# A change to a kernel

A Trainium2 kernel in raw Bass for eight cores. Each change is traced through the code before it is run; then its result is given, and at the end why.

## The reference

~~~python
import jax, jax.numpy as jnp
from jax import lax
import numpy as np
D_MODEL = 2048
BATCH = 16
SEQ = 2048
DEPTH = 2
WIDTH_POOL = D_MODEL // 4
WIDTH_CONV = (3 * D_MODEL) // 8
WIDTH_SGU = D_MODEL - WIDTH_POOL - WIDTH_CONV
POOL_WINDOWS = (2, 4, 8, 16)
N_POOL_GROUPS = len(POOL_WINDOWS)
POOL_GROUP_DIM = WIDTH_POOL // N_POOL_GROUPS
CONV_WIDTH = 31
N_SGU_HEADS = 6
SGU_HEAD_DIM = WIDTH_SGU // N_SGU_HEADS
CHUNK = 128
D_FF = 4 * D_MODEL
IN_WIDTH = WIDTH_POOL + 2 * WIDTH_CONV + 2 * WIDTH_SGU
N_MOD = 6
LN_EPS = 1e-5
ALPHA = (2.0 * DEPTH) ** 0.25
BETA = (8.0 * DEPTH) ** -0.25
MOD_INIT = 0.5
kernel_name = 'hybrid_pool_conv_sgu_deepnorm_block'
def _layer_norm(x, g, b):
    xf = x.astype(jnp.float32)
    mu = jnp.mean(xf, axis=-1, keepdims=True)
    var = jnp.mean(jnp.square(xf - mu), axis=-1, keepdims=True)
    y = (xf - mu) * lax.rsqrt(var + LN_EPS)
    return (y * g.astype(jnp.float32) + b.astype(jnp.float32)).astype(x.dtype)
def _causal_mean_minus_self(a, window):
    S = a.shape[1]
    af = a.astype(jnp.float32)
    cs = jnp.cumsum(af, axis=1)
    lagged = jnp.pad(cs, ((0, 0), (window, 0), (0, 0)))[:, :S]
    count = jnp.minimum(jnp.arange(1, S + 1, dtype=jnp.float32), float(window))
    mean = (cs - lagged) / count[None, :, None]
    return (mean - af).astype(a.dtype)
def _pool_mixer(a, w_grp, ls):
    B, S, _ = a.shape
    a = a.reshape(B, S, N_POOL_GROUPS, POOL_GROUP_DIM)
    pooled = jnp.stack([_causal_mean_minus_self(a[:, :, g], w) for g, w in enumerate(POOL_WINDOWS)], axis=2)
    y = jnp.einsum('bsgc,gcd->bsgd', pooled, w_grp)
    return y.reshape(B, S, WIDTH_POOL) * ls
def _conv_module(val, gate, conv_w, conv_b, ln_g, ln_b):
    h = val * jax.nn.sigmoid(gate)
    h = lax.conv_general_dilated(
        h, conv_w[:, None, :].astype(h.dtype), window_strides=(1,),
        padding=[(CONV_WIDTH - 1, 0)],
        dimension_numbers=('NWC', 'WIO', 'NWC'),
        feature_group_count=WIDTH_CONV) + conv_b
    h = _layer_norm(h, ln_g, ln_b)
    return jax.nn.silu(h)
def _sgu(z, w_s, b_s, ln_g, ln_b):
    z = jax.nn.gelu(z, approximate=False)
    u, v = jnp.split(z, 2, axis=-1)
    v = _layer_norm(v, ln_g, ln_b)
    B, S, _ = v.shape
    n_chunks = S // CHUNK
    v = v.reshape(B, n_chunks, CHUNK, N_SGU_HEADS, SGU_HEAD_DIM)
    mask = jnp.tril(jnp.ones((CHUNK, CHUNK), dtype=w_s.dtype))
    v = jnp.einsum('hts,bnshd->bnthd', w_s * mask, v) + b_s.T[:, :, None]
    return u * v.reshape(B, S, WIDTH_SGU)
def setup_inputs(seed: int = 0) -> dict:
    key = jax.random.key(seed)
    ks = jax.random.split(key, 24)
    f32 = jnp.float32
    nrm = lambda k, shape, s: jax.random.normal(k, shape, f32) * s
    L, D = DEPTH, D_MODEL
    return {
        'x': nrm(ks[0], (BATCH, SEQ, D), 1.0),
        'c': nrm(ks[1], (BATCH, D), 1.0),
        'w_mod': nrm(ks[2], (L, D, N_MOD * D), MOD_INIT * D ** -0.5),
        'b_mod': nrm(ks[3], (L, N_MOD * D), 0.02),
        'w_in': nrm(ks[4], (L, D, IN_WIDTH), D ** -0.5),
        'w_pool': nrm(ks[5], (L, N_POOL_GROUPS, POOL_GROUP_DIM, POOL_GROUP_DIM), POOL_GROUP_DIM ** -0.5),
        'ls_pool': 1.0 + nrm(ks[6], (L, WIDTH_POOL), 0.02),
        'conv_w': nrm(ks[7], (L, CONV_WIDTH, WIDTH_CONV), CONV_WIDTH ** -0.5),
        'conv_b': nrm(ks[8], (L, WIDTH_CONV), 0.02),
        'ln_conv_g': 1.0 + nrm(ks[9], (L, WIDTH_CONV), 0.02),
        'ln_conv_b': nrm(ks[10], (L, WIDTH_CONV), 0.02),
        'w_sgu': nrm(ks[11], (L, N_SGU_HEADS, CHUNK, CHUNK), CHUNK ** -0.5),
        'b_sgu': 1.0 + nrm(ks[12], (L, N_SGU_HEADS, CHUNK), 0.02),
        'ln_sgu_g': 1.0 + nrm(ks[13], (L, WIDTH_SGU), 0.02),
        'ln_sgu_b': nrm(ks[14], (L, WIDTH_SGU), 0.02),
        'w_out': nrm(ks[15], (L, D, D), BETA * D ** -0.5),
        'ln_mix_g': 1.0 + nrm(ks[16], (L, D), 0.02),
        'ln_mix_b': nrm(ks[17], (L, D), 0.02),
        'w_ff1': nrm(ks[18], (L, D, D_FF), D ** -0.5),
        'w_ff2': nrm(ks[19], (L, D_FF, D), BETA * D_FF ** -0.5),
        'ln_ff_g': 1.0 + nrm(ks[20], (L, D), 0.02),
        'ln_ff_b': nrm(ks[21], (L, D), 0.02),
    }
def reference(x, c, w_mod, b_mod, w_in, w_pool, ls_pool, conv_w, conv_b, ln_conv_g, ln_conv_b,
              w_sgu, b_sgu, ln_sgu_g, ln_sgu_b, w_out, ln_mix_g, ln_mix_b,
              w_ff1, w_ff2, ln_ff_g, ln_ff_b):
    c_act = jax.nn.silu(c)
    split_at = [WIDTH_POOL, WIDTH_POOL + WIDTH_CONV, WIDTH_POOL + 2 * WIDTH_CONV]
    for l in range(DEPTH):
        mod = c_act @ w_mod[l] + b_mod[l]
        sh_m, sc_m, g_m, sh_f, sc_f, g_f = [m[:, None, :] for m in jnp.split(mod, N_MOD, axis=-1)]
        h = x * (1.0 + sc_m) + sh_m
        p = h @ w_in[l]
        a, val, gate, z = jnp.split(p, split_at, axis=-1)
        y_pool = _pool_mixer(a, w_pool[l], ls_pool[l])
        y_conv = _conv_module(val, gate, conv_w[l], conv_b[l], ln_conv_g[l], ln_conv_b[l])
        y_sgu = _sgu(z, w_sgu[l], b_sgu[l], ln_sgu_g[l], ln_sgu_b[l])
        y = jnp.concatenate([y_pool, y_conv, y_sgu], axis=-1) @ w_out[l]
        x = _layer_norm(ALPHA * x + g_m * y, ln_mix_g[l], ln_mix_b[l])
        h = x * (1.0 + sc_f) + sh_f
        f = jnp.square(jax.nn.relu(h @ w_ff1[l])) @ w_ff2[l]
        x = _layer_norm(ALPHA * x + g_f * f, ln_ff_g[l], ln_ff_b[l])
    return x
~~~

## The kernel

This version passes the check below. Parts that the changes do not touch are left out, as marked.

~~~python
import numpy as np
import concourse.bass as bass
import concourse.mybir as mybir
from concourse.bass_utils import run_bass_kernel_spmd
from contextlib import ExitStack
F32 = mybir.dt.float32
BF16 = mybir.dt.bfloat16
U8 = mybir.dt.uint8
I32 = mybir.dt.int32
F32R = mybir.dt.float32r
AF = mybir.ActivationFunctionType
ALU = mybir.AluOpType
D = 2048
KC = 16
T = 512
# ... lines 16 to 36 left out
HALO = 16
HW = 64 + HALO
# ... lines 39 to 44 left out
    def __init__(self, space, lo, hi, name=""):
        self.space, self.lo, self.hi, self.name = space, lo, hi, name
# ... lines 47 to 57 left out
class Eng:
    def __init__(self, h, sem, is_pe=False):
        self.h, self.sem, self.is_pe = h, sem, is_pe
        self.known = {}
class K:
    def __init__(self, nc, es):
        self.nc, self.es = nc, es
        self.dry = False
        self.eng = {}
        for name, h in (("pe", nc.tensor), ("act", nc.scalar), ("dve", nc.vector),
                        ("pool", nc.gpsimd), ("sp", nc.sync)):
            self.eng[name] = Eng(h, self.newsem("e_" + name), is_pe=(name == "pe"))
    def newsem(self, name):
        return Sem(self.es.enter_context(self.nc.semaphore(name)))
    def _waits(self, E, reads, writes):
        deps = {}
        def add(tk):
            s, v = tk
            if deps.get(s, 0) < v:
                deps[s] = v
# ... lines 78 to 87 left out
        for s, v in deps.items():
            if s is E.sem and E.is_pe:
# ... lines 90 to 94 left out
    def op(self, eng, fn, reads=(), writes=(), inc=True):
        if self.dry:
            return None
        E = self.eng[eng]
        self._waits(E, reads, writes)
        ins = fn()
        v = E.sem.count + 1
        if inc:
            ins.then_inc(E.sem.h, 1)
            E.sem.count += 1
        for R in reads:
            if R.r.get(E.sem, 0) < v:
                R.r[E.sem] = v
        for R in writes:
            R.w = (E.sem, v)
            R.r = {}
        return ins
    def dma(self, q, out, in_, reads, writes, sem, **kw):
# ... lines 113 to 117 left out
        ins.then_inc(sem.h, 16)
        sem.count += 16
        for R in reads:
            R.r[sem] = sem.count
        for R in writes:
            R.w = (sem, sem.count)
# ... lines 124 to 128 left out
class Buf:
    def __init__(self, arena_ap, lo, nbytes, name):
        self.a, self.lo, self.nbytes, self.name = arena_ap, lo, nbytes, name
        self.reg = Region("sb", lo, lo + nbytes, name)
        self._subs = {}
    def v(self, dt, lo=0, n=None):
        esz = 4 if dt in (F32, I32, F32R) else (2 if dt == BF16 else 1)
        if n is None:
            n = (self.nbytes - lo) // esz
        return self.a[:, self.lo + lo:self.lo + lo + n * esz].bitcast(dt)
    def sub(self, lo, nbytes):
        key = (lo, nbytes)
        if key not in self._subs:
            self._subs[key] = Region("sb", self.lo + lo, self.lo + lo + nbytes, f"{self.name}[{lo}]")
        return self._subs[key]
class Bg:
    def __init__(self, items, s0, s1):
        self.items, self.s0, self.s1, self.done = items, s0, s1, 0
    def pump(self, i):
        want = len(self.items) * (i + 1 - self.s0) / float(self.s1 - self.s0)
        while self.done < len(self.items) and self.done < want:
            self.items[self.done]()
            self.done += 1
    def flush(self):
        while self.done < len(self.items):
            self.items[self.done]()
            self.done += 1
def build_program(npair):
# ... lines 157 to 159 left out
        return nc.dram_tensor(name, shape, dt, kind=kind).ap()
# ... lines 161 to 173 left out
    xp_d = dram("xp", [ntile * 128, KC * T], F32, "Internal")
    hs_d = dram("hs", [12 * 128, T], BF16, "Internal")
    cs_d = dram("cs", [6 * 128, 2 * T], BF16, "Internal")
    Region._all = {}
    es = ExitStack()
    with es:
        k = K(nc, es)
        ARENA = 225088
        arena = es.enter_context(nc.sbuf_tensor("arena", [128, ARENA], U8))[:, :]
        psum = es.enter_context(nc.psum_tensor("ps", [128, 8 * 512], F32))[:, :]
        banks = [psum[:, i * 512:(i + 1) * 512] for i in range(8)]
        bank_r = [Region("ps", i * 2048, (i + 1) * 2048, f"bank{i}") for i in range(8)]
        SUMB, SQB = 6, 7
        st = {}
        def nextbank():
            i = st["rr"] % 6
            st["rr"] += 1
            return banks[i], bank_r[i]
        cur = [0]
        def alloc(name, nbytes):
            lo = (cur[0] + 63) // 64 * 64
            cur[0] = lo + nbytes
            assert cur[0] <= ARENA, (name, cur[0])
# ... lines 197 to 203 stand in the diff
        uo = [U0]
        def ualloc(name, nbytes):
            lo = (uo[0] + 63) // 64 * 64
            uo[0] = lo + nbytes
            assert uo[0] <= U0 + USIZE, (name, uo[0] - U0)
            return Buf(arena, lo, nbytes, name)
        Y = [ualloc("yA", 16384), ualloc("yB", 16384)]
        HG = [ualloc("hgA", 48 * HW * 2), ualloc("hgB", 48 * HW * 2)]
# ... lines 212 to 218 stand in the diff
        ACQ = [alloc("acqA", 2048), alloc("acqB", 2048)]
        SQ = [alloc(f"sq{i}", 2048) for i in range(2)]
        IOTA = Buf(arena, SQ[0].lo, 512, "iota")
        IOTF = Buf(arena, SQ[1].lo, 512, "iotf")
        FT = [alloc(f"ft{i}", 576 * 4) for i in range(2)]
        ONEF = alloc("onef", 512)
        ONEB = alloc("oneb", 256)
        WMT = alloc("wmt", 768 * 2)
        WPB = alloc("wpb", 512 * 2)
        CH = alloc("ch", 768 * 4)
        PP = alloc("pp", NPP * 4)
        DER = alloc("der", 6 * L_ALL * 32 * 4)
        INVC = alloc("invc", 256)
        CW = [Buf(arena, Y[i].lo + 10240, CE * 2, f"cw{i}") for i in range(2)]
        cstore = {}
        VGP = Buf(arena, VGR[0].lo, 2048, "vgp")
        HPP = Buf(arena, HP[0].lo, 2048, "hpp")
        assert VGR[1].lo == VGR[0].lo + 1024 and HP[1].lo == HP[0].lo + 1024
        AHALO = alloc("ahalo", 2 * 64 * 4)
        HHALO = alloc("hhalo", 2 * 48 * 4 * 2)
        SMALL = [alloc(f"small{i}", 128) for i in range(8)]
        SM2 = alloc("sm2", 64)
        C2 = alloc("c2", 128)
        C2B = alloc("c2b", 64)
        BMD = alloc("bmd", NGC * 4)
        CST = alloc("cst", 16)
        ppo = {}
        o = 0
        for nm, n in PPN:
            ppo[nm] = (o, n)
# ... lines 249 to 251 left out
            a = o + l * per + i0
            return PP.v(F32)[:, a:a + n]
        csem = k.newsem("csem")
        NRS = 8
        ringsem = [k.newsem(f"ring{i}") for i in range(NRS)]
        ringsw = [k.newsem(f"ringsw{i}") for i in range(NRS)]
        stsem = [k.newsem(f"wst{i}") for i in range(NRS)]
        cvsem = [k.newsem(f"cv{i}") for i in range(2)]
        cvsw = [k.newsem(f"cvsw{i}") for i in range(2)]
        cvst = [k.newsem(f"cvst{i}") for i in range(2)]
# ... lines 262 to 268 stand in the diff
        cst = CST.v(F32)
        onef, oneb = ONEF.v(F32), ONEB.v(BF16)
        xT = [b_.v(F32).rearrange("p (k t) -> p k t", t=T) for b_ in X]
        hT = [b_.v(BF16).rearrange("p (k t) -> p k t", t=T) for b_ in HT]
        yT = [b_.v(BF16).rearrange("p (k t) -> p k t", t=T) for b_ in Y]
        h1T = [b_.v(BF16).rearrange("p (k t) -> p k t", t=T) for b_ in H1]
        UV = arena[:, U0:U0 + USIZE].bitcast(BF16)
        hg0 = HG[0].lo - U0
        assert HG[1].lo - HG[0].lo == 48 * HW * 2
        hg = UV[:, hg0 // 2:hg0 // 2 + 2 * 48 * HW].rearrange("p (b g t) -> p b g t", b=2, t=HW)
        vln = [b_.v(BF16).rearrange("p (b f) -> p b f", f=768) for b_ in VLN]
        aT = [b_.v(F32) for b_ in AT]
        ft = [b_.v(F32) for b_ in FT]
        a8s = [v.rearrange("q (p s) -> q p s", s=72) for v in aT]
        f8s = [v.rearrange("q (p s) -> q p s", s=72) for v in ft]
        sq = [b_.v(F32) for b_ in SQ]
        acc, acq = [b_.v(F32) for b_ in ACC], [b_.v(F32) for b_ in ACQ]
# ... lines 286 to 288 left out
        ahalo = AHALO.v(F32).rearrange("p (b g t) -> p b g t", b=2, t=16)
        hhalo = HHALO.v(BF16).rearrange("p (b g t) -> p b g t", b=2, t=4)
        invc = INVC.v(F32)
# ... lines 292 to 294 left out
        def xr(b, kc):
            return X[b].sub(kc * 2048, 2048)
        def hr(b, kc):
            return HT[b].sub(kc * 1024, 1024)
        def yr(b, kc):
            return Y[b].sub(kc * 1024, 1024)
# ... lines 301 to 304 left out
        SHM, S1M, GMA, SHF, S1F, GFA = range(6)
# ... lines 306 to 311 left out
        def dr(kind, g):
            if (kind, g) not in dreg:
                n = len(dreg)
                dreg[(kind, g)] = Region("dram", n, n + 1, f"{kind}{g}")
            return dreg[(kind, g)]
# ... lines 317 to 327 left out
        def ring_fill():
            if k.dry:
                return
            while ring["issued"] < len(order):
                kind, g = order[ring["issued"]]
# ... lines 333 to 336 left out
                lo = min(spots, key=lambda a: ring["last"].get(a, -1))
# ... lines 338 to 349 left out
                else:
# ... lines 351 to 358 left out
                    else:
                        k.dma("sp", buf.v(BF16), b_d[rows, :], [dr(kind, g)], [buf.reg], ringsem[s])
# ... lines 361 to 363 left out
        def w_get(kind, g):
# ... lines 365 to 373 left out
            if i in ring["st"]:
                out, kind_, g_, s = ring["st"].pop(i)
                k.dma("sp", out, buf.v(BF16), [buf.reg], [dr(kind_, g_)], stsem[s])
# ... lines 377 to 385 left out
        def mm16(wv, e0, wreg, rhs, rregs, bank, bankr, ks=range(KC)):
# ... lines 387 to 392 left out
        def setup():
            for buf, src in ((C2, c2_d), (BMD, bmod_d), (PP, pp_d)):
                k.dma("sp", buf.v(F32), src, [], [buf.reg], csem)
# ... lines 396 to 476 left out
        def x_load(ph, b, q):
            r0 = (b * npair + ph[2]) * 128
            src, rr = xsrc(ph, b, q)
            k.dma("sp", X[b].v(F32, q * 8192, 2048), src[r0:r0 + 128, q * 2048:(q + 1) * 2048],
                  rr, [xr(b, q * 4 + j) for j in range(4)], x0sem[b * 4 + q])
        def x_park(ph, b, q):
            r0 = (b * npair + ph[2]) * 128
            last = ph[0] == "F" and ph[1] == L_ALL - 1
            k.dma("act", (y_d if last else xp_d)[r0:r0 + 128, q * 2048:(q + 1) * 2048], X[b].v(F32, q * 8192, 2048),
                  [xr(b, q * 4 + j) for j in range(4)],
                  [dr("y" if last else "xp", (b * npair + ph[2]) * 4 + q)], psem[b * 4 + q])
        def h_op(b, l, msc, msh, kc, src, srcr, eng="act"):
            rr = [srcr, derr(msc, l, kc), derr(msh, l, kc)]
# ... lines 490 to 497 left out
        def h_items(b, l, msc, msh):
            return [lambda kc=kc: h_op(b, l, msc, msh, kc, xT[b][:, kc, :], xr(b, kc)) for kc in range(KC)]
        def hstream_items(ph):
            seq = [(b, kc) for b in range(2) for kc in range(KC)]
            msc, msh = (S1M, SHM) if ph[0] == "M" else (S1F, SHF)
            def ld(i):
                b, kc = seq[i]
                r0 = (b * npair + ph[2]) * 128
                src, rr = xsrc(ph, b, kc // 4)
                k.dma("sp", ft[i % 2][:, 0:T], src[r0:r0 + 128, kc * T:(kc + 1) * T],
                      rr, [FT[i % 2].reg], xsem[i % 2])
            def use(i):
                b, kc = seq[i]
                h_op(b, ph[1], msc, msh, kc, ft[i % 2][:, 0:T], FT[i % 2].reg)
# ... lines 512 to 514 left out
        def ln_stats_items(b, nfeat, ec, fp):
            inv = 1.0 / nfeat
            def sa():
                k.op("pe", lambda: nc.tensor.matmul(banks[SUMB], lhsT=onef, rhs=acc[b], start=True, stop=True),
                     [ONEF.reg, ACC[b].reg], [bank_r[SUMB]])
                k.op("pe", lambda: nc.tensor.matmul(banks[SQB], lhsT=onef, rhs=acq[b], start=True, stop=True),
                     [ONEF.reg, ACQ[b].reg], [bank_r[SQB]])
            def sb():
                k.op("act", lambda: nc.scalar.activation(out=acc[b], in_=banks[SUMB], func=AF.Square, scale=inv),
                     [bank_r[SUMB]], [ACC[b].reg])
            def sc():
                k.op("dve", lambda: nc.vector.scalar_tensor_tensor(
                    out=acc[b], in0=banks[SQB], scalar=inv, in1=acc[b], op0=ALU.mult, op1=ALU.subtract),
                    [bank_r[SQB], ACC[b].reg], [ACC[b].reg])
                k.op("act", lambda: nc.scalar.activation(out=acc[b], in_=acc[b], func=AF.Sqrt,
# ... lines 530 to 564 stand in the diff
                op0=ALU.mult, op1=ALU.add), [bankr, xr(b, oc), derr(gm, l, oc)], [xr(b, oc)])
            if not stat:
                return
            if oc == 0:
                k.op("act", lambda: nc.scalar.activation(out=acq[b], in_=xT[b][:, 0, :], func=AF.Square),
                     [xr(b, 0)], [ACQ[b].reg])
                return
            k.op("act", lambda: nc.scalar.activation(out=sq[i], in_=xT[b][:, oc, :], func=AF.Square),
                 [xr(b, oc)], [SQ[i].reg])
            p0, r0 = (xT[b][:, 0, :], xr(b, 0)) if oc == 1 else (acc[b], ACC[b].reg)
            k.op("pool", lambda: nc.gpsimd.tensor_tensor(out=acc[b], in0=p0, in1=xT[b][:, oc, :], op=ALU.add),
                 [r0, xr(b, oc)], [ACC[b].reg])
            k.op("pool", lambda: nc.gpsimd.tensor_tensor(out=acq[b], in0=acq[b], in1=sq[i], op=ALU.add),
                 [ACQ[b].reg, SQ[i].reg], [ACQ[b].reg])
        def phase(pi_):
            kind, l, p = phases[pi_]
            first = p == 0
            prev = phases[pi_ - 1] if pi_ else None
            nxt = phases[pi_ + 1] if pi_ + 1 < len(phases) else None
            ticks, att, bgs = [], {}, []
            def at(t, fn):
                att.setdefault(t, []).append(fn)
            hold = {}
            def shared(key, kind, g, begin, end, body):
                if begin:
                    hold[key] = w_get(kind, g)
                if k.dry:
# ... lines 592 to 594 left out
                if end:
                    w_free(w)
            def in_chunk(b, unit, half, evict, begin, end):
                def body(w):
                    bank, bankr = nextbank()
                    mm16(w[1].v(BF16), half * 2048, w[1].reg, lambda kc: hT[b][:, kc, :],
                         lambda kc: hr(b, kc), bank, bankr)
                    evict(bank, bankr)
                shared("in", "w", l * NU + unit, begin, end, body)
            def ev_gate(b, c):
                def f(bank, bankr):
# ... lines 606 to 622 stand in the diff
                      hs_d[r0:r0 + 128, :].rearrange("q (g s) -> q g s", s=64),
                      [dr("hs", b * 6 + c)], [hgr(b, c)], hrsem[b * 6 + c])
            def hg_halo():
# ... lines 626 to 634 stand in the diff
                k.op("dve", lambda: nc.vector.tensor_copy(
                    out=hg[:, b, g, 0:16].rearrange("q g (j t) -> q g j t", t=4)[:, :, :, 1:4],
                    in_=hg[:, b, g, HW - 16:HW].rearrange("q g (j t) -> q g j t", t=4)[:, :, :, 0:3]),
# ... lines 638 to 644 stand in the diff
                cnt = fetched.get(("c", g), 0)
                fetched[("c", g)] = cnt + 1
                if k.dry:
                    return
                buf, i = CW[u % 2], u % 2
                rows = slice(g * 128, (g + 1) * 128)
                if cnt <= need_of("c", g):
                    k.dma("pool", buf.v(BF16), wcv_d[rows, :], [], [buf.reg], cvsw[i], max_dma_last_dim=8192)
                else:
                    k.dma("sp", buf.v(BF16), wcvb_d[rows, :], [dr("c", g)], [buf.reg], cvsem[i])
                cstore[u] = cnt == need_of("c", g)
            def conv(u):
                if k.dry:
# ... lines 658 to 661 left out
                if cstore[u]:
                    g = l * NCV + u
                    k.dma("sp", wcvb_d[g * 128:(g + 1) * 128, :], wv, [cw.reg], [dr("c", g)], cvst[u % 2])
                bank, bankr = nextbank()
                for gi in range(4):
                    g = u * 4 + gi
                    for d in range(5):
                        e0 = (gi * 5 + d) * 128
                        k.op("pe", lambda gi=gi, g=g, d=d, e0=e0: nc.tensor.matmul(
                            bank[:, gi * 128:(gi + 1) * 128], lhsT=wv[:, e0:e0 + 128],
                            rhs=hg[:, :, g, HALO - 4 * d:HW - 4 * d], start=(d == 0), stop=(d == 4)),
                            [cw.reg, hgr(0, c), hgr(1, c)], [bankr], inc=(gi == 3 and d == 4))
                i = u % 2
                k.op("dve", lambda: nc.vector.tensor_tensor(
                    out=CO[i].v(BF16).rearrange("q (g t) -> q g t", t=128),
                    in0=bank.rearrange("q (g t) -> q g t", t=128),
                    in1=ppv("cb", l, u * 4, 4).unsqueeze(2).to_broadcast([128, 4, 128]), op=ALU.add),
                    [bankr, PP.reg], [CO[i].reg])
            def cs_store(u):
                c, i = u // 2, u % 2
                k.dma("sp", cs_d[c * 128:(c + 1) * 128, i * 512:(i + 1) * 512], CO[i].v(BF16),
                      [CO[i].reg], [dr("cs", u)], cwsem[i])
            def yc_load(b, c):
                k.dma("sp", yT[b][:, 4 + c, :].rearrange("q (p s) -> q p s", s=64),
                      cs_d[c * 128:(c + 1) * 128, :].rearrange(
                          "(p c) (g b s) -> (c g) p b s", p=8, g=8, b=2)[:, :, b, :],
                      [dr("cs", 2 * c), dr("cs", 2 * c + 1)], [yr(b, 4 + c)], crsem[b * 6 + c])
            def csb(b, c):
                o = (SQ, AT)[b][c % 2]
                return o.v(BF16, (c // 2 % 2) * 1024, 512), o.sub((c // 2 % 2) * 1024, 1024)
            def csq(b, c):
                v, vr = csb(b, c)
                k.op("act", lambda: nc.scalar.activation(out=v, in_=yT[b][:, 4 + c, :], func=AF.Square),
                     [yr(b, 4 + c)], [vr])
            def cstats(b, c):
                v, vr = csb(b, c)
                k.op("pe", lambda: nc.tensor.matmul(banks[SUMB], lhsT=oneb, rhs=yT[b][:, 4 + c, :],
                                                   start=(c == 0), stop=(c == 5)),
                     [ONEB.reg, yr(b, 4 + c)], [bank_r[SUMB]], inc=(c == 5))
                k.op("pe", lambda: nc.tensor.matmul(banks[SQB], lhsT=oneb, rhs=v, start=(c == 0), stop=(c == 5)),
# ... lines 702 to 709 stand in the diff
                    o = cnb(b, c)
                    ov = o.v(F32, 0, T)
# ... lines 712 to 719 stand in the diff
                    o = cnb(b, c)
                    k.op("act", lambda c=c, o=o: nc.scalar.activation(
                        out=yT[b][:, 4 + c, :], in_=o.v(F32, 0, T), func=AF.Silu,
# ... lines 723 to 777 stand in the diff
                bank, bankr = nextbank()
                k.op("pe", lambda: nc.tensor.matmul(bank, lhsT=wpb[:, g, :], rhs=yT[b][:, g, :], start=True,
                                                   stop=True), [WPB.reg, yr(b, g)], [bankr])
                k.op("act", lambda: nc.scalar.activation(
                    out=yT[b][:, g, :], in_=bank, func=AF.Identity, scale=ppv("ls", l, g), bias=0.0),
                    [bankr, PP.reg], [yr(b, g)])
            def vgs(b, tb, i):
                if i == 0:
                    return Y[b].v(F32, 10240 + tb * 1024, 256), Y[b].sub(10240 + tb * 1024, 1024)
                if i == 1:
                    return HG[b].v(F32, tb * 1024, 256), HG[b].sub(tb * 1024, 1024)
                return VGR[b].v(F32), VGR[b].reg
            def zv(b, tb, i):
                def body(w):
                    wv = w[1].v(BF16)
                    bank, bankr = nextbank()
                    for kc in range(KC):
                        k.op("pe", lambda kc=kc: nc.tensor.matmul(
                            bank[:, 0:256], lhsT=hT[b][:, kc, tb:T:4],
                            rhs=wv[:, kc * 256:(kc + 1) * 256], start=(kc == 0), stop=(kc == KC - 1)),
                            [w[1].reg, hr(b, kc)], [bankr], inc=(kc == KC - 1))
# ... lines 799 to 860 left out
            def ff1(b, j, begin, end):
                def body(w):
# ... lines 863 to 869 left out
                    k.op("dve", lambda: nc.vector.scalar_tensor_tensor(
                        out=h1T[b][:, j % 32, :], in0=bank, scalar=0.0, in1=ft[f][:, 0:T], op0=ALU.is_gt,
                        op1=ALU.mult), [bankr, FT[f].reg], [h1r(b, j % 32)])
# ... lines 873 to 880 left out
            if kind == "M":
                for c in range(6):
                    for half, ev in ((0, ev_gate), (1, ev_val)):
                        for b in range(2):
                            ticks.append(lambda b=b, c=c, half=half, ev=ev: in_chunk(
                                b, U_GV + c, half, ev(b, c), half == 0 and b == 0, half == 1 and b == 1))
                    for b in range(2):
                        at(4 * c + 3 + b, lambda b=b, c=c: hs_store(b, c))
                        at(4 * c + 6, lambda b=b, c=c: hg_load(b, c))
                        at(4 * c + 9, lambda b=b, c=c: hg_fill(b, c))
                    for j in range(2):
                        at(4 * c + 10 + 2 * j, lambda c=c, j=j: conv(2 * c + j))
                        at(4 * c + 11 + 2 * j, lambda c=c, j=j: cs_store(2 * c + j))
                    for b in range(2):
                        at(4 * c + 14, lambda b=b, c=c: yc_load(b, c))
                for u in range(NCV):
                    at(max(u + 1, 2 * u + 6), lambda u=u: conv_fetch(u))
                at(33, hg_save)
                for g in range(4):
# ... lines 900 to 905 stand in the diff
                        for b in range(2):
                            ticks.append(lambda b=b, tb=tb, i=i: zv(b, tb, i))
                            if i == 2:
                                at(49 + 2 * tb + b, lambda b=b, tb=tb: zfin(b, tb))
                for h in range(0, 6, 2):
                    for b in range(2):
                        for h_ in (h, h + 1):
                            ticks.append(lambda b=b, h=h_: in_chunk(
                                b, U_ZU + h // 2, h % 2, ev_zu(b, h), h % 2 == 0 and b == 0, h % 2 == 1 and b == 1))
                            at(min(67, len(ticks)), lambda b=b, h=h_: sgu(b, h))
# ... lines 916 to 929 stand in the diff
                    bgs.append(Bg(ln_mix_items(0, l), 84, 99))
                else:
                    for oc in range(KC):
                        for b in range(2):
                            ticks.append(lambda b=b, oc=oc: out_chunk(
                                b, oc, oc % 2 == 0 and b == 0, oc % 2 == 1 and b == 1))
                    bgs.append(Bg(hstream_items(nxt), 69, 98))
                assert len(ticks) == 100
                xl = (30, 60)
                own = pi_ == 0
                hg_halo()
            else:
                own = prev == ("M", l, p)
                if own:
                    bgs.append(Bg(ln_mix_items(1, l), 0, 14))
                    for j in range(16):
                        ticks.append(lambda j=j: ff1(0, j, j % 2 == 0, j % 2 == 1))
                for j in range(16 if own else 0, 32):
                    for b in range(2):
                        ticks.append(lambda b=b, j=j: ff1(
                            b, j, j % 2 == 0 and b == 0, j % 2 == 1 and b == 1))
                if own:
                    for j in range(16):
                        ticks.append(lambda j=j: ff1(1, j, j % 2 == 0, j % 2 == 1))
                assert len(ticks) == 64
                for oc in range(KC):
                    for b in range(2):
                        ticks.append(lambda b=b, oc=oc: ff2(b, oc, 0, b == 0, b == 1))
                for j in range(32, 64):
                    for b in range(2):
                        ticks.append(lambda b=b, j=j: ff1(
                            b, j, j % 2 == 0 and b == 0, j % 2 == 1 and b == 1))
                assert len(ticks) == 160
                if nxt is None:
                    for b in range(2):
                        for oc in range(KC):
                            ticks.append(lambda b=b, oc=oc: ff2(b, oc, 1, True, True))
                    bgs.append(Bg(pend_items(pi_, 0), 176, 190))
                else:
                    for oc in range(KC):
                        for b in range(2):
                            ticks.append(lambda b=b, oc=oc: ff2(b, oc, 1, b == 0, b == 1))
                    bgs.append(Bg(hstream_items(nxt), 160, 190))
# ... lines 973 to 979 stand in the diff
                at(20, lambda: layer_consts(0))
            if phases[pi_] == ("M", 0, 1):
                bgs.append(Bg(mod_items(range(24, 40)), 24, 82))
            if kind == "F" and l == 0:
                nf = [q for q in phases if q[0] == "F" and q[1] == 0]
                fi = nf.index(phases[pi_])
                if fi == 0:
                    bgs.append(Bg(mod_items(range(40, 48)), 16, 60))
                if fi == 1:
                    bgs.append(Bg(mod_items(range(48, 72) if npair > 2 else range(48, 96)), 20, 158))
                if fi == 2:
                    bgs.append(Bg(mod_items(range(72, 96)), 20, 158))
                if fi == npair - 1:
                    bgs.append(Bg([lambda g=g: precast("w", NU + g) for g in range(U_F1)]
                                  + [lambda g=g: precast("z", 3 + g) for g in range(3)]
                                  + [lambda g=g: precast("c", NCV + g) for g in range(NCV)], 20, 158))
                    at(159, lambda: layer_consts(1))
            for t, f in enumerate(ticks):
# ... lines 998 to 1000 left out
                for b_ in bgs:
                    if t >= b_.s0:
                        b_.pump(t)
            for b_ in bgs:
                b_.flush()
            assert not att or max(att) < len(ticks)
# ... lines 1007 to 1030 left out
        for dry in (True, False):
# ... lines 1032 to 1040 left out
def _units_for_layer(w_in, conv_w, w_out, w_ff1, w_ff2):
# ... lines 1042 to 1061 left out
    for d in range(5):
        for pi in range(8):
            for po in range(8):
                lag = 8 * d + po - pi
# ... lines 1066 to 1070 left out
def _prep_shared(inp):
# ... lines 1072 to 1084 left out
    names = dict(lncg="ln_conv_g", lncb="ln_conv_b", lnsg="ln_sgu_g", lnsb="ln_sgu_b", ls="ls_pool",
                 lnmg="ln_mix_g", lnmb="ln_mix_b", lnfg="ln_ff_g", lnfb="ln_ff_b")
# ... lines 1087 to 1119 left out
~~~

## The check

Each version is built for the chip and then run in the instruction-level simulator with its race detector on. The run must end, and the outputs must be finite and agree with the reference within bounds. A version can fail by a data race, a semaphore race, a deadlock, NaN or inf, wrong values, a read of memory that it has not written, or a refusal by the build. The simulator fills memory that was never written with NaN and refuses most reads of bytes that still belong to an earlier tile.

## Change 1, to the kernel above

~~~diff
--- before.py
+++ after.py
@@ -197,7 +197,7 @@
             return Buf(arena, lo, nbytes, name)
         X = [alloc("xA", 32768), alloc("xB", 32768)]
         HT = [alloc("hA", 16384), alloc("hB", 16384)]
-        USIZE = 71168
+        USIZE = 72192
         U0 = (cur[0] + 63) // 64 * 64
         UB = alloc("u", USIZE)
         H1 = [Buf(arena, U0, 32768, "h1A"), Buf(arena, U0 + 32768, 32768, "h1B")]
@@ -212,7 +212,7 @@
         VLN = [ualloc("vlnA", 4 * 768 * 2), ualloc("vlnB", 4 * 768 * 2)]
         VGR = [ualloc(f"vg{i}", 1024) for i in range(2)]
         AT = [ualloc("aA", 576 * 4), ualloc("aB", 576 * 4)]
-        HP = [ualloc("hpA", 1024), ualloc("hpB", 1024)]
+        HP = [ualloc(f"hp{i}", 1024) for i in range(3)]
         CO = [ualloc("co0", 1024), ualloc("co1", 1024)]
         RG = alloc("ring", RING)
         ACC = [alloc("accA", 2048), alloc("accB", 2048)]
@@ -262,7 +262,7 @@
         x0sem = [k.newsem(f"x0s{i}") for i in range(8)]
         xsem = [k.newsem(f"xs{i}") for i in range(2)]
         psem = [k.newsem(f"ps{i}") for i in range(8)]
-        hwsem = [k.newsem(f"hw{i}") for i in range(2)]
+        hwsem = [k.newsem(f"hw{i}") for i in range(3)]
         hrsem = [k.newsem(f"hr{i}") for i in range(12)]
         cwsem = [k.newsem(f"cw{i}") for i in range(2)]
         crsem = [k.newsem(f"cr{i}") for i in range(12)]
@@ -530,35 +530,39 @@
                                                         bias=cst[:, ec:ec + 1], scale=1.0),
                      [ACC[b].reg, CST.reg], [ACC[b].reg])
             def sd():
-                k.op("dve", lambda: nc.vector.reciprocal(out=banks[SQB], in_=acc[b]), [ACC[b].reg], [bank_r[SQB]])
+                k.op("dve", lambda: nc.vector.reciprocal(out=acc[b], in_=acc[b]), [ACC[b].reg], [ACC[b].reg])
             return ([sa] if fp else []) + [sb, sc, nop, sd]
-        def main_ln_items(b, l, gname, bname, after):
+        def main_ln_items(b, l, gname, bname, after, eng):
             items = [nop] + ln_stats_items(b, float(D), 1, True)
             def norm(kc):
                 k.op("dve", lambda: nc.vector.scalar_tensor_tensor(
                     out=xT[b][:, kc, :], in0=banks[SUMB], scalar=-1.0 / D, in1=xT[b][:, kc, :],
                     op0=ALU.mult, op1=ALU.add), [xr(b, kc), bank_r[SUMB]], [xr(b, kc)])
-                k.op("dve", lambda: nc.vector.tensor_tensor(
-                    out=xT[b][:, kc, :], in0=banks[SQB], in1=xT[b][:, kc, :], op=ALU.mult),
-                    [xr(b, kc), bank_r[SQB]], [xr(b, kc)])
+                h = nc.vector if eng == "dve" else nc.gpsimd
+                k.op(eng, lambda: h.tensor_tensor(
+                    out=xT[b][:, kc, :], in0=acc[b], in1=xT[b][:, kc, :], op=ALU.mult),
+                    [xr(b, kc), ACC[b].reg], [xr(b, kc)])
             def aff(kc):
                 k.op("act", lambda: nc.scalar.activation(
                     out=xT[b][:, kc, :], in_=xT[b][:, kc, :], func=AF.Identity,
                     scale=ppv(gname, l, kc), bias=ppv(bname, l, kc)), [xr(b, kc), PP.reg], [xr(b, kc)])
+                if after[kc] is not None:
+                    after[kc]()
+            lag = 1 if eng == "dve" else 2
             for kc in range(KC):
-                items.append(lambda kc=kc: (norm(kc), aff(kc)))
-                if after[kc] is not None:
-                    items.append(after[kc])
+                items.append(lambda kc=kc: (norm(kc), aff(kc - lag) if kc >= lag else None))
+            for kc in range(KC - lag, KC):
+                items.append(lambda kc=kc: aff(kc))
             return items
         def ln_mix_items(b, l):
-            return main_ln_items(b, l, "lnmg", "lnmb", h_items(b, l, S1F, SHF))
-        def pend_items(i, b):
+            return main_ln_items(b, l, "lnmg", "lnmb", h_items(b, l, S1F, SHF), "dve")
+        def pend_items(i, b, eng="dve"):
             kind, l, p = phases[i]
             after = [None] * KC
             for q in range(4):
                 after[q * 4 + 3] = lambda q=q: x_park(phases[i], b, q)
             g, be = ("lnmg", "lnmb") if kind == "M" else ("lnfg", "lnfb")
-            return main_ln_items(b, l, g, be, after)
+            return main_ln_items(b, l, g, be, after, eng)
         def resid(b, l, gm, oc, bank, bankr, i, stat):
             k.op("dve", lambda: nc.vector.scalar_tensor_tensor(
                 out=xT[b][:, oc, :], in0=bank, scalar=dsc(gm, l, oc, b), in1=xT[b][:, oc, :],
@@ -606,17 +610,22 @@
                     k.op("act", lambda: nc.scalar.activation(out=ft[b][:, 0:T], in_=bank, func=AF.Sigmoid),
                          [bankr], [FT[b].reg])
                 return f
+            def hp(b, c):
+                i = (2 * c + b) % 3
+                return HP[i], hwsem[i]
             def ev_val(b, c):
                 def f(bank, bankr):
+                    o = hp(b, c)[0]
                     k.op("dve", lambda: nc.vector.tensor_tensor(
-                        out=HP[b].v(BF16), in0=bank, in1=ft[b][:, 0:T], op=ALU.mult),
-                        [bankr, FT[b].reg], [HP[b].reg])
+                        out=o.v(BF16), in0=bank, in1=ft[b][:, 0:T], op=ALU.mult),
+                        [bankr, FT[b].reg], [o.reg])
                 return f
             def hs_store(b, c):
+                o, sem = hp(b, c)
                 r0 = (b * 6 + c) * 128
                 k.dma("sp", hs_d[r0:r0 + 128, :].rearrange("(p c) (g s) -> (c g) p s", p=8, g=8),
-                      HP[b].v(BF16).rearrange("q (p s) -> q p s", s=64),
-                      [HP[b].reg], [dr("hs", b * 6 + c)], hwsem[b])
+                      o.v(BF16).rearrange("q (p s) -> q p s", s=64),
+                      [o.reg], [dr("hs", b * 6 + c)], sem)
             def hg_load(b, c):
                 r0 = (b * 6 + c) * 128
                 k.dma("sp", hg[:, b, c * 8:c * 8 + 8, HALO:HW],
@@ -626,9 +635,9 @@
                 for b in range(2):
                     rr = [hgr(b, c) for c in range(6)]
                     if first:
-                        k.op("pool", lambda: nc.gpsimd.memset(hg[:, b, :, 0:HALO:4], 0.0), [], rr)
+                        k.op("dve", lambda: nc.vector.memset(hg[:, b, :, 0:HALO:4], 0.0), [], rr)
                     else:
-                        k.op("pool", lambda: nc.gpsimd.tensor_copy(out=hg[:, b, :, 0:HALO:4], in_=hhalo[:, b]),
+                        k.op("dve", lambda: nc.vector.tensor_copy(out=hg[:, b, :, 0:HALO:4], in_=hhalo[:, b]),
                              [HHALO.sub(b * 384, 384)], rr)
             def hg_fill(b, c):
                 g = slice(c * 8, c * 8 + 8)
@@ -638,7 +647,7 @@
                     [hgr(b, c)], [hgr(b, c)])
             def hg_save():
                 for b in range(2):
-                    k.op("pool", lambda: nc.gpsimd.tensor_copy(out=hhalo[:, b], in_=hg[:, b, :, HW - 13:HW:4]),
+                    k.op("dve", lambda: nc.vector.tensor_copy(out=hhalo[:, b], in_=hg[:, b, :, HW - 13:HW:4]),
                          [hgr(b, c) for c in range(6)], [HHALO.sub(b * 384, 384)])
             def conv_fetch(u):
                 g = l * NCV + u
@@ -702,8 +711,8 @@
                      [ONEB.reg, vr], [bank_r[SQB]], inc=True)
             def cnb(b, c):
                 if b == 0:
-                    return [ACC[0], ACQ[0], ACC[1], ACQ[1], SQ[0], SQ[1]][c]
-                return [ACC[1], ACQ[1], AT[0], AT[1], VGP, HPP][c]
+                    return [ACQ[0], ACC[1], ACQ[1], SQ[0], SQ[1], ACC[0]][c]
+                return [ACQ[1], AT[0], AT[1], VGP, HPP, ACC[1]][c]
             def conv_ln_items(b):
                 items = ln_stats_items(b, 768.0, 0, False)
                 def nrm(c):
@@ -712,8 +721,8 @@
                     k.op("dve", lambda: nc.vector.scalar_tensor_tensor(
                         out=ov, in0=banks[SUMB], scalar=-1.0 / 768.0, in1=yT[b][:, 4 + c, :],
                         op0=ALU.mult, op1=ALU.add), [yr(b, 4 + c), bank_r[SUMB]], [o.reg])
-                    k.op("dve", lambda: nc.vector.tensor_tensor(out=ov, in0=banks[SQB], in1=ov, op=ALU.mult),
-                         [o.reg, bank_r[SQB]], [o.reg])
+                    k.op("dve", lambda: nc.vector.tensor_tensor(out=ov, in0=acc[b], in1=ov, op=ALU.mult),
+                         [o.reg, ACC[b].reg], [o.reg])
                 return items + [lambda c=c: nrm(c) for c in range(6)]
             def conv_act(b):
                 for c in range(6):
@@ -723,55 +732,59 @@
                         scale=ppv("lncg", l, c), bias=ppv("lncb", l, c)), [o.reg, PP.reg], [yr(b, 4 + c)])
             def ev_a(b, g):
                 def f(bank, bankr):
-                    ahr = AHALO.sub((b * 4 + g) * 64, 64)
-                    ah = ahalo[:, b, g].rearrange("q (p s) -> q p s", s=2)
                     a8 = a8s[b]
-                    if first:
-                        k.op("pool", lambda: nc.gpsimd.memset(a8[:, :, 0:8:4], 0.0), [], [AT[b].reg])
-                    else:
-                        k.op("pool", lambda: nc.gpsimd.tensor_copy(out=a8[:, :, 0:8:4], in_=ah),
-                             [ahr], [AT[b].reg])
                     k.op("act", lambda: nc.scalar.activation(
                         out=a8[:, :, 8:72], in_=bank.rearrange("q (p s) -> q p s", s=64), func=AF.Copy),
                         [bankr, AT[b].reg], [AT[b].reg])
-                    k.op("dve", lambda: nc.vector.tensor_copy(
-                        out=a8[:, :, 0:8].rearrange("q p (j t) -> q p j t", t=4)[:, :, :, 1:4],
-                        in_=a8[:, :, 64:72].rearrange("q p (j t) -> q p j t", t=4)[:, :, :, 0:3]),
-                        [AT[b].reg], [AT[b].reg])
-                    w = 2 << g
-                    src, srcr = a8, AT[b].reg
-                    def add(dst, dstr, src, srcr, po, so, pi, si, np_, ns):
-                        k.op("dve", lambda: nc.vector.tensor_tensor(
-                            out=dst[:, po:po + np_, so:so + ns], in0=src[:, po:po + np_, so:so + ns],
-                            in1=src[:, pi:pi + np_, si:si + ns], op=ALU.add), [srcr, dstr], [dstr])
-                    c = 1
-                    i = 0
-                    while c < w:
-                        dst, dstr = f8s[i % 2], FT[i % 2].reg
-                        if c < 8:
-                            add(dst, dstr, src, srcr, c, 0, 0, 0, 8 - c, 72)
-                            add(dst, dstr, src, srcr, 0, 4, 8 - c, 0, c, 68)
-                        else:
-                            add(dst, dstr, src, srcr, 0, 8, 0, 4, 8, 64)
-                        src, srcr = dst, dstr
-                        c *= 2
-                        i += 1
-                    y8 = yT[b][:, g, :].rearrange("q (p s) -> q p s", s=64)
-                    k.op("dve", lambda: nc.vector.scalar_tensor_tensor(
-                        out=y8, in0=src[:, :, 8:72], scalar=1.0 / w, in1=a8[:, :, 8:72],
-                        op0=ALU.mult, op1=ALU.subtract), [srcr, AT[b].reg], [yr(b, g)])
-                    if first:
-                        sm8 = SM2.v(F32).rearrange("q (p s) -> q p s", s=2)
-                        k.op("dve", lambda: nc.vector.tensor_tensor(
-                            out=sm8, in0=src[:, :, 8:16:4],
-                            in1=invc[:, g * 16:(g + 1) * 16].rearrange("q (p s) -> q p s", s=2),
-                            op=ALU.mult), [srcr, INVC.reg], [SM2.reg])
-                        k.op("dve", lambda: nc.vector.tensor_tensor(
-                            out=y8[:, :, 0:8:4], in0=sm8, in1=a8[:, :, 8:16:4], op=ALU.subtract),
-                            [SM2.reg, AT[b].reg], [yr(b, g)])
-                    k.op("pool", lambda: nc.gpsimd.tensor_copy(out=ah, in_=a8[:, :, 67:72:4]),
-                         [AT[b].reg], [ahr])
                 return f
+            def pool_a(b, g):
+                if k.dry:
+                    return
+                ahr = AHALO.sub((b * 4 + g) * 64, 64)
+                ah = ahalo[:, b, g].rearrange("q (p s) -> q p s", s=2)
+                a8 = a8s[b]
+                if first:
+                    k.op("dve", lambda: nc.vector.memset(a8[:, :, 0:8:4], 0.0), [], [AT[b].reg])
+                else:
+                    k.op("dve", lambda: nc.vector.tensor_copy(out=a8[:, :, 0:8:4], in_=ah),
+                         [ahr], [AT[b].reg])
+                k.op("dve", lambda: nc.vector.tensor_copy(
+                    out=a8[:, :, 0:8].rearrange("q p (j t) -> q p j t", t=4)[:, :, :, 1:4],
+                    in_=a8[:, :, 64:72].rearrange("q p (j t) -> q p j t", t=4)[:, :, :, 0:3]),
+                    [AT[b].reg], [AT[b].reg])
+                w = 2 << g
+                src, srcr = a8, AT[b].reg
+                def add(dst, dstr, src, srcr, po, so, pi, si, np_, ns):
+                    k.op("dve", lambda: nc.vector.tensor_tensor(
+                        out=dst[:, po:po + np_, so:so + ns], in0=src[:, po:po + np_, so:so + ns],
+                        in1=src[:, pi:pi + np_, si:si + ns], op=ALU.add), [srcr, dstr], [dstr])
+                c = 1
+                i = 0
+                while c < w:
+                    dst, dstr = f8s[i % 2], FT[i % 2].reg
+                    if c < 8:
+                        add(dst, dstr, src, srcr, c, 0, 0, 0, 8 - c, 72)
+                        add(dst, dstr, src, srcr, 0, 4, 8 - c, 0, c, 68)
+                    else:
+                        add(dst, dstr, src, srcr, 0, 8, 0, 4, 8, 64)
+                    src, srcr = dst, dstr
+                    c *= 2
+                    i += 1
+                y8 = yT[b][:, g, :].rearrange("q (p s) -> q p s", s=64)
+                k.op("dve", lambda: nc.vector.scalar_tensor_tensor(
+                    out=y8, in0=src[:, :, 8:72], scalar=1.0 / w, in1=a8[:, :, 8:72],
+                    op0=ALU.mult, op1=ALU.subtract), [srcr, AT[b].reg], [yr(b, g)])
+                if first:
+                    sm8 = SM2.v(F32).rearrange("q (p s) -> q p s", s=2)
+                    k.op("dve", lambda: nc.vector.tensor_tensor(
+                        out=sm8, in0=src[:, :, 8:16:4],
+                        in1=invc[:, g * 16:(g + 1) * 16].rearrange("q (p s) -> q p s", s=2),
+                        op=ALU.mult), [srcr, INVC.reg], [SM2.reg])
+                    k.op("dve", lambda: nc.vector.tensor_tensor(
+                        out=y8[:, :, 0:8:4], in0=sm8, in1=a8[:, :, 8:16:4], op=ALU.subtract),
+                        [SM2.reg, AT[b].reg], [yr(b, g)])
+                k.op("dve", lambda: nc.vector.tensor_copy(out=ah, in_=a8[:, :, 67:72:4]),
+                     [AT[b].reg], [ahr])
             def pmm(b, g):
                 if k.dry:
                     return
@@ -900,6 +913,7 @@
                     for b in range(2):
                         ticks.append(lambda b=b, g=g: in_chunk(
                             b, U_A + g // 2, g % 2, ev_a(b, g), g % 2 == 0 and b == 0, g % 2 == 1 and b == 1))
+                        at(25 + 2 * g + b, lambda b=b, g=g: pool_a(b, g))
                         at(32 + 2 * g + b, lambda b=b, g=g: pmm(b, g))
                 for i in range(3):
                     for tb in range(4):
@@ -916,14 +930,15 @@
                 for c in range(6):
                     at(35 + c, lambda c=c: csq(0, c))
                     at(38 + c, lambda c=c: cstats(0, c))
-                    at(52 + c, lambda c=c: csq(1, c))
-                    at(54 + c, lambda c=c: cstats(1, c))
+                    at(54 + c, lambda c=c: csq(1, c))
+                    at(57 + c, lambda c=c: cstats(1, c))
                 at(57, lambda: conv_act(0))
-                at(67, lambda: conv_act(1))
+                sep = nxt == ("F", l, p)
+                at(72 if sep else 68, lambda: conv_act(1))
                 assert len(ticks) == 68
                 bgs.append(Bg(conv_ln_items(0), 44, 51))
-                bgs.append(Bg(conv_ln_items(1), 60, 67))
-                if nxt == ("F", l, p):
+                bgs.append(Bg(conv_ln_items(1), 63, 70 if sep else 67))
+                if sep:
                     for b in range(2):
                         for oc in range(KC):
                             ticks.append(lambda b=b, oc=oc: out_chunk(b, oc, oc % 2 == 0, oc % 2 == 1))
@@ -973,7 +988,8 @@
                 assert len(ticks) == 192
                 xl = (44, 60)
             if not own:
-                bgs.append(Bg(pend_items(pi_ - 1, 0) + pend_items(pi_ - 1, 1), 0, 34 if kind == "M" else 40))
+                eng = "pool" if kind == "M" and prev[0] == "F" else "dve"
+                bgs.append(Bg(pend_items(pi_ - 1, 0, eng) + pend_items(pi_ - 1, 1, eng), 0, 30 if kind == "M" else 40))
                 bgs.append(Bg([lambda b=b, q=q: x_load(phases[pi_], b, q) for b in range(2) for q in range(4)], *xl))
             if phases[pi_] == ("M", 0, 0):
                 bgs.append(Bg(mod_items(range(16, 24)), 22, 64))
~~~

### Trace

1. The diff, hunk by hunk.
- `USIZE` goes from 71168 to 72192. `HP` becomes three 1024-byte slots, and `hwsem` becomes three semaphores.
- `sd` writes the reciprocal to `acc[b]` in SBUF instead of `banks[SQB]`.
- `main_ln_items` multiplies by `acc[b]` on DVE or Pool, and `aff` lags by 1 or 2.
- `pend_items` gains `eng`.
- `hp(b, c)` picks a slot for `ev_val` and `hs_store`.
- `hg_halo` and `hg_save` move from Pool to DVE.
- `cnb` is permuted. `nrm` multiplies by `acc[b]`.
- `ev_a` is split. `pool_a` runs one tick later and entirely on DVE.
- The ticks for `csq(1)`, `cstats(1)`, `conv_act(1)` and `conv_ln_items(1)` move. Pending LN ends at 30 and may run on Pool.

2. Union space, in bytes. Y is 32768. HG is 2*48*80*2 = 15360, giving 48128. VLN is 12288, giving 60416. VGR is 2048, giving 62464. AT is 2*2304, giving 67072. HP is 3072, giving 70144. CO is 2048, giving 72192. That equals `USIZE` exactly, and every size is a multiple of 64. `HP[1].lo == HP[0].lo + 1024` still holds, so `HPP` covers slots 0 and 1. The arena total needs `RING` and `NPP`, which are left out, so it cannot be formed; growth is 1024 bytes.

3. HP slots: (c,b) = (0,0), (0,1), (1,0), (1,1) give i = 0, 1, 2, 0. The last, (5,1), gives 11 % 3 = 2. Could two stores share a semaphore in flight? `ev_val` for the fourth chunk writes `o.reg`, and the store left `R.r[sem]` on it, so DVE waits for the full count. The next store reads that write. One DMA is in flight per semaphore, and the suspicion closes.

4. Main LN: does anything overwrite `acc[b]` between `sd` and the last `norm`? The chain is `Square` into acc, subtract, `Sqrt`, then reciprocal in place. `norm` writes only `xT[b][:, kc, :]` and reads `ACC[b].reg`. The Pool operands `out=xT`, `in0=acc[b]`, `in1=xT` are all SBUF; the PSUM operand stays in the DVE instruction. GpSimd has no PSUM access, and it is asked for none here.

5. Lagged `aff`. With lag 1, items are norm(0), then norm(1)+aff(0), up to norm(15)+aff(14), then aff(15). With lag 2 the tail is aff(14) and aff(15). Each kc is covered once, and `after[kc]` follows its own `aff`, so `x_park` for q=3 comes after kc 15. Pending work ends at 30 and `x_load` starts at 30; both name `xr`, so reuse is ordered.

6. Conv LN, `nrm(c)` for b=0. `cnb` gives ACQ0, ACC1, ACQ1, SQ0, SQ1, ACC0. At c=0, `ov` is ACQ0: the first DVE instruction writes `banks[SUMB]*(-1/768) + yT` there. The second is `out=ov, in0=acc[b], in1=ov`, with acc[0] holding the reciprocal deviation. The product is right. At c=3, `ov` is SQ0, and acc[0] is still intact. Right again.

7. Same loop, c=5: `o` is `ACC[0]`, so `ov` is `ACC[0].v(F32, 0, T)`. These are the same 2048 bytes as `acc[0]`. Does placing it last save the statistic? The first instruction has `out=ov`, so it replaces the reciprocal deviation with the centred value. The second then reads `in0=acc[0]` and `in1=ov`, both the centred value, and writes its square. The deviation has been lost between the two instructions. In the old code it lived in `banks[SQB]`, which `ov` never covered.

8. b=1: `cnb(1, 5)` is `ACC[1]`, and `acc[1]` is the factor, so the same thing happens. `conv_act` then applies `Silu` with `lncg` and `lncb` to (h-mu)^2 for channels 640 to 767. These go to `yT[b][:, 9, :]`, which feeds the out projection for every token in both layers. Values stay finite. The semaphore waits around both instructions are in order (`[o.reg, ACC[b].reg]` after a write of `o.reg`), so neither a race nor a stale read is involved.

9. Size. The normalised value is signed with unit variance. The square is nonnegative on another scale. 128 of 2048 mixer channels carry an error about as large as their signal, roughly a fifth of y in norm, passed through gate, residual and a second layer. That is far above bf16 rounding. The exact bound is not printed.

10. `pool_a`. `ev_a(b,g)` runs at tick 24+2g+b, its `pool_a` is attached to 25+2g+b, and `ev_a(b,g+1)` comes at 26+2g+b. For g=0, b=0 this is 24, 25, 26. The `ACT` copy fills columns 8:72, then DVE fills 0:8:4 and the other halo columns before `add` reads them. The last, g=3, b=1, is 31 and 32, and `pmm` comes at 39. `ahalo` is read before it is rewritten in the same call. All accesses name `AT[b].reg`, FT or `ahr`.

11. Moved statistics. `csq(1)` writes SQ-like scratch in AT at 54 to 59, `cstats(1)` reads to 62, and LN starts at 63, where `nrm` reuses AT. `conv_act(0)` at 57 reads ACC1 and ACQ1 before LN(1) rewrites ACC1 at 63. With `sep`, ticks 68 to 83 are b=0 and write ACC0, ACQ0 and SQ, none of them in `cnb(1)`. Without it, `conv_act(1)` at 68 reads ACQ1, and b=1's `resid` first comes at 69. The order of attached items within a tick is left out; the registered regions order the accesses that are issued.

12. Weighing. No build refusal, unordered access or cyclic wait follows from the printed lines; the arena total is the only open sum. The c=5 alias in `nrm` is certain on every schedule and for both batches. The forecast is a run that ends with finite outputs that miss the reference.

Verdict before the run: it gives wrong values (chance of passing: 4 in 100).

### Result

The version gave wrong values.

~~~text
output 0 (16, 2048, 2048): relative error 2.128e-02 (under 2e-2 is asked for); farthest at (5, 1121, 1056): -0.5666658878326416 for -0.230177104473114
~~~

## Trying a fix

Steps 7 and 8 name the fault. The squared sixth conv chunk of both batches explains output 0's relative error of 2.128e-02 against 2e-2; element (5, 1121, 1056) is only the farthest. A repair can keep `acc[b]` until the product; `banks[SQB]` is free then.

~~~diff
--- before.py
+++ after.py
@@ -719,9 +719,10 @@
                     o = cnb(b, c)
                     ov = o.v(F32, 0, T)
+                    mid, midr = (banks[SQB], bank_r[SQB]) if o is ACC[b] else (ov, o.reg)
                     k.op("dve", lambda: nc.vector.scalar_tensor_tensor(
-                        out=ov, in0=banks[SUMB], scalar=-1.0 / 768.0, in1=yT[b][:, 4 + c, :],
-                        op0=ALU.mult, op1=ALU.add), [yr(b, 4 + c), bank_r[SUMB]], [o.reg])
-                    k.op("dve", lambda: nc.vector.tensor_tensor(out=ov, in0=acc[b], in1=ov, op=ALU.mult),
-                         [o.reg, ACC[b].reg], [o.reg])
+                        out=mid, in0=banks[SUMB], scalar=-1.0 / 768.0, in1=yT[b][:, 4 + c, :],
+                        op0=ALU.mult, op1=ALU.add), [yr(b, 4 + c), bank_r[SUMB]], [midr])
+                    k.op("dve", lambda: nc.vector.tensor_tensor(out=ov, in0=mid, in1=acc[b], op=ALU.mult),
+                         [midr, ACC[b].reg], [o.reg])
                 return items + [lambda c=c: nrm(c) for c in range(6)]
             def conv_act(b):
~~~

At c=5 the centred value goes to `banks[SQB]`, whose sums `sc` has already consumed, so the product reads an intact `acc[b]`. No space is added, and each DVE instruction has one PSUM input. The bank's next matmul comes later (`cstats(1, 0)` at tick 57 for batch 0) and waits through `bank_r[SQB]`. The remaining risk is a second numerical fault hidden behind an error so close to the bound. Chance of passing: 92 in 100.

The patched version passed the check.

The pass confirms steps 7 and 8: with `acc[b]` left intact until the product, the output agrees within the bound, and the feared second fault did not show. The patch cures the arithmetic and keeps change 1. It gives up one thing: `banks[SQB]` is occupied again for the sixth chunk, so the bank's next matmul waits for that product. The patched version was not run on a chip.

## Why change 1 failed

The rule comes from the code: a value that a loop reads on every trip cannot share bytes with a scratch output written before the last read. Before the change the reciprocal deviation stayed in `banks[SQB]`, which no buffer returned by `cnb` covers, so any order of that list was safe. A chip would compute the same wrong product, because the instructions themselves say so; not run.

The trace in hindsight. The forecast was right; steps 7 and 8 decided it. Step 10's "All accesses name `AT[b].reg`, FT or `ahr`" is too narrow: `pool_a` also names `yr(b, g)` and, where `first` holds, `SM2.reg` and `INVC.reg`. `ev_a` also names `bankr`. These too are registered, so its conclusion stands. Its "`ahalo` is read before it is rewritten" holds only where `first` does not; where `first` holds, `ahalo` is only written. Step 5's "Pending work ends at 30 and `x_load` starts at 30" holds for M phases only; in an F phase that is not `own` the ticks are 40 and 44, again in order. Step 1's "Pending LN ends at 30 and may run on Pool" has the same limit, and only the multiply by `acc[b]` goes to Pool, in an M phase that follows an F phase. Step 9's "roughly a fifth of y in norm" is a guess that no run measures. The output was only about 6 percent over the bound, so the miss was less secure than step 9's "far above bf16 rounding" suggests. Step 12 left the arena total open; besides `RING` and `NPP`, which step 2 names, it needs `NGC` and `L_ALL`, whose definitions are left out too; the version built and ran, which settles it. Step 11 left the order inside a tick to unseen lines; the patched version keeps those ticks and passed with the race detector on.

To carry over. When a change moves a value that a loop reads on every trip into another buffer, check every scratch list of that loop for the same bytes, the last entry included: placing it last does not help when the trip writes the scratch before it reads the statistic.
